# DRAM layout and load/store split of a hand-scheduled add-plus-GELU kernel

A Trainium2 kernel in Tile, reviewed for correctness before it was run.

## The reference

~~~python
import numpy as np
def setup_inputs():
    batch, dim = 1024, 4096
    return {
        "x": np.random.randn(batch, dim).astype(np.float32),
        "y": np.random.randn(batch, dim).astype(np.float32),
    }
def reference(x: np.ndarray, y: np.ndarray) -> np.ndarray:
    z = x + y
    return (0.5 * z * (1 + np.tanh(np.sqrt(2 / np.pi) * (z + 0.044715 * z ** 3)))).astype(np.float32)
import numpy as _np_drawn
_drawn = setup_inputs
def setup_inputs():
    _np_drawn.random.seed(135702034)
    return _drawn()
~~~

## The kernel before

This version passed the check below.

~~~python
from contextlib import ExitStack
import concourse.bass as bass
import concourse.tile as tile
from concourse import bass_utils, mybir
from concourse._compat import with_exitstack
def begin_early(nc, count):
    head, body = (b.instructions for b in nc.main_func.blocks[:2])
    SP = mybir.EngineType.SP
    moved = [i for i in body if i.engine == SP and isinstance(i, mybir.InstDMACopy)][:count]
    assert not any(i.sync_info and i.sync_info.on_wait for i in moved)
    assert all(i.regs_accessed() == ((), ()) for i in moved)
    at = next(k for k, i in enumerate(head) if i.engine == SP)
    for k, i in enumerate(moved):
        body.remove(i)
        head.insert(at + k, i)
def wait_late(nc):
    body, end = (b.instructions for b in nc.main_func.blocks[1:3])
    last = [i for i in body if isinstance(i, mybir.InstDMACopy)][-1]
    (sem,) = [u.id for u in last.sync_info.on_update]
    all_done = end[0]
    reset = next(i for i in end if isinstance(i, mybir.InstDrain) and i.is_reset_sema)
    at = end.index(reset)
    clear = end[at + 1]
    first, stop = reset.reset_range_start, reset.reset_range_stop
    assert all_done.engine == mybir.EngineType.SP and reset.engine == mybir.EngineType.Pool
    assert isinstance(clear, mybir.InstISA) and clear.engine == mybir.EngineType.Pool
    waits = all_done.sync_info.on_wait
    (its,) = [w for w in waits if w.id == sem]
    end[0] = mybir.InstDrain(
        name=all_done.name, engine=all_done.engine, debug=all_done.debug, is_reset_sema=False,
        sync_info=mybir.SyncInfo(on_wait=[w for w in waits if w.id != sem], on_update=[]),
    )
    parts = []
    for f, e in ((first, sem), (sem + 1, stop)):
        if f < e:
            nc.gpsimd.sem_clear(range(f, e))
            parts.append(nc.cur_bb.bb.instructions.pop())
    end[at + 1 : at + 2] = parts
    end.append(
        mybir.InstEventSemaphore(
            name=clear.name, engine=mybir.EngineType.Activation, debug=clear.debug,
            sync_info=mybir.SyncInfo(
                on_wait=[its],
                on_update=[
                    mybir.SyncUpdate(
                        sync_type="semaphore", id=sem, ant_name=its.ant_name,
                        update_mode="sem-sub-imm", update_value=its.wait_value,
                    )
                ],
            ),
        )
    )
@with_exitstack
def kernel_body(
    ctx: ExitStack,
    tc: tile.TileContext,
    x: bass.AP,
    y: bass.AP,
    out: bass.AP,
):
    nc = tc.nc
    P = nc.NUM_PARTITIONS
    fp32 = mybir.dt.float32
    act = mybir.ActivationFunctionType
    N, D = x.shape
    assert N % P == 0
    TOT = N // P * D
    xv, yv, ov = (a.rearrange("(p n) d -> p (n d)", p=P) for a in (x, y, out))
    HALF = TOT // 2
    xloads = [HALF, HALF]
    yloads = [16384, 16384]
    stores = [16384, 16384]
    chunks = [1024, 1024] + [2048] * 7 + [512, 1536] + [2048] * 6 + [1024, 512, 512]
    copies = {2: 0, 3: 2048, 4: 0, 5: 2048, 6: 0, 9: 0, 10: 512, 11: 2048}
    on_vector = [0, 1, 2, 3, 4, 5, 6, 9, 10, 11, 13, 14, 15, 16, 17, 18, 19]
    on_gpsimd = [7, 8, 12]
    on_scalar = [("copy", c) for c in (2, 3, 4, 5, 6)] + [("gelu", 0), ("gelu", 1)] + [("copy", c) for c in (9, 10, 11)] + [("gelu", c) for c in range(2, 20)]
    held = {7: 1}
    def ranges(sizes):
        ends = [sum(sizes[: i + 1]) for i in range(len(sizes))]
        assert ends[-1] == TOT
        return [(e - f, e) for e, f in zip(ends, sizes)]
    xr, yr, sr, cr = (ranges(r) for r in (xloads, yloads, stores, chunks))
    C = len(cr)
    assert sorted(on_vector + on_gpsimd) == list(range(C))
    assert sorted(c for what, c in on_scalar if what == "gelu") == list(range(C))
    def over(rs, lo, hi):
        return [i for i, (a, b) in enumerate(rs) if a < hi and b > lo]
    pool_sb = ctx.enter_context(tc.tile_pool(name="xz", bufs=1))
    pool_y = ctx.enter_context(tc.tile_pool(name="y", bufs=1))
    pool_ps = ctx.enter_context(tc.tile_pool(name="ps", bufs=1, space=bass.MemoryType.PSUM))
    one = pool_sb.tile([P, 992], fp32, tag="one", name="one")
    zt = pool_sb.tile([P, TOT], fp32, tag="z", name="z")
    yt = pool_y.tile([P, HALF], fp32, tag="y", name="y")
    ps = pool_ps.tile([P, 4096], fp32, tag="ps", name="ps")
    adds = {}
    def in_psum(c):
        a, b = cr[c]
        return ps[:, copies[c] : copies[c] + b - a]
    def load_x(i):
        a, b = xr[i]
        nc.sync.dma_start(out=zt[:, a:b], in_=xv[:, a:b])
    def load_y(i):
        a, b = yr[i]
        o = a % HALF
        nc.sync.dma_start(out=yt[:, o : o + b - a], in_=yv[:, a:b])
    def store(i):
        a, b = sr[i]
        nc.sync.dma_start(out=ov[:, a:b], in_=zt[:, a:b])
    def copy(c):
        a, b = cr[c]
        nc.scalar.copy(out=in_psum(c), in_=zt[:, a:b])
    def add(c):
        a, b = cr[c]
        o = a % HALF
        eng = nc.gpsimd if c in on_gpsimd else nc.vector
        first = in_psum(c) if c in copies else zt[:, a:b]
        ins = eng.tensor_add(out=zt[:, a:b], in0=first, in1=yt[:, o : o + b - a])
        adds[c] = ins.ins
        if c in held:
            tc.add_manual_dep(
                ins.ins,
                adds[held[c]].name,
                mybir.DependencyInfo(mybir.DependencyClass.Sync, mybir.DependencyReason.DATA),
                reason="GpSimd's adds run beside VectorE adds that read one operand from PSUM",
            )
    def gelu(c):
        a, b = cr[c]
        nc.scalar.activation(out=zt[:, a:b], in_=zt[:, a:b], func=act.Gelu_apprx_tanh)
    def earlier_user(c):
        lo, hi = copies[c], copies[c] + chunks[c]
        before = [k for k in copies if k < c and copies[k] < hi and copies[k] + chunks[k] > lo]
        return [(add, k) for k in before]
    sp = [(load_y, i) for i in over(yr, 0, HALF)] + [(load_x, 0), (load_x, 1)]
    sp += [(load_y, i) for i in over(yr, HALF, TOT)]
    sp += [(store, i) for i in range(len(stores))]
    pool = [(add, c) for c in on_gpsimd]
    dve = [(add, c) for c in on_vector]
    acts = [(gelu if what == "gelu" else copy, c) for what, c in on_scalar]
    needs = {
        load_x: lambda i: [],
        load_y: lambda i: [(add, c) for c in over(cr, yr[i][0] - HALF, yr[i][1] - HALF)],
        copy: lambda c: [(load_x, i) for i in over(xr, *cr[c])] + earlier_user(c),
        add: lambda c: [(load_x, i) for i in over(xr, *cr[c])]
        + [(load_y, i) for i in over(yr, *cr[c])]
        + [(copy, k) for k in copies if k == c]
        + [(add, k) for h, k in held.items() if h == c],
        gelu: lambda c: [(add, c)],
        store: lambda i: [(gelu, c) for c in over(cr, *sr[i])],
    }
    queues = [sp, pool, acts, dve]
    done = set()
    with tc.manual_schedule():
        nc.vector.memset(one[:, :1], 0.0)
        nc.scalar.activation(out=one[:, :1], in_=one[:, :1], func=act.Gelu_apprx_tanh)
        while any(queues):
            moved = False
            for q in queues:
                while q and all(n in done for n in needs[q[0][0]](q[0][1])):
                    fn, arg = q.pop(0)
                    fn(arg)
                    done.add((fn, arg))
                    moved = True
                    if q is not sp:
                        break
            assert moved, [q[:1] for q in queues]
    ctx.close()
    tc.close()
    tc.compile()
    begin_early(nc, 2)
    wait_late(nc)
_INS = ['x', 'y']
_OUTS = [((1024, 4096), 'float32')]
def kernel(**inputs):
    import numpy as _np
    import concourse.bacc as _bacc
    import concourse.tile as _tile
    from concourse import mybir as _mybir
    from concourse.bass_utils import run_bass_kernel_spmd as _run
    nc = _bacc.Bacc("TRN2", target_bir_lowering=False, num_devices=1)
    arrays, args = {}, []
    for name in _INS:
        a = _np.ascontiguousarray(inputs[name])
        if a.dtype.kind in "iu":
            a = a.astype(_np.int64)
        arrays[f"in_{name}_dram"] = a
        args.append(nc.dram_tensor(f"in_{name}_dram", a.shape, _mybir.dt.from_np(a.dtype), kind="ExternalInput").ap())
    for i, (shape, dtype) in enumerate(_OUTS):
        dt = _mybir.dt.from_np(_np.dtype(dtype))
        args.append(nc.dram_tensor(f"out_{i}_dram", shape, dt, kind="ExternalOutput").ap())
    with _tile.TileContext(nc) as tc:
        kernel_body(tc, *args)
    r = _run(nc, [arrays], core_ids=[0])
    got = tuple(r.results[0][f"out_{i}_dram"] for i in range(len(_OUTS)))
    return got[0]
~~~

## The change

The kernel computes tanh-approximated GELU of `x + y` with a hand-written order for each engine. This version cuts the first half of each array into a 704-column piece and a 15680-column piece. It also lays DRAM out as three contiguous blocks, so that every transfer reads or writes one unbroken region. Both first-half `y` loads are now the ones started early in the entry block, and the large first-half store is issued ahead of the small one.

~~~diff
--- before.py
+++ after.py
@@ -64,13 +64,21 @@
     act = mybir.ActivationFunctionType
     N, D = x.shape
     assert N % P == 0
     TOT = N // P * D
-    xv, yv, ov = (a.rearrange("(p n) d -> p (n d)", p=P) for a in (x, y, out))
+    blocks = [(704, 16384), (16384, TOT), (0, 704)]
+    def rows(array, lo, hi):
+        flat, at = array.rearrange("n d -> (n d)"), 0
+        for f, e in blocks:
+            if f <= lo and hi <= e:
+                own = flat[P * at : P * (at + e - f)].rearrange("(p c) -> p c", p=P)
+                return own[:, lo - f : hi - f]
+            at += e - f
+        raise AssertionError((lo, hi))
     HALF = TOT // 2
-    xloads = [HALF, HALF]
-    yloads = [16384, 16384]
-    stores = [16384, 16384]
+    xloads = [704, 15680, HALF]
+    yloads = [704, 15680, HALF]
+    stores = [704, 15680, HALF]
     chunks = [1024, 1024] + [2048] * 7 + [512, 1536] + [2048] * 6 + [1024, 512, 512]
     copies = {2: 0, 3: 2048, 4: 0, 5: 2048, 6: 0, 9: 0, 10: 512, 11: 2048}
     on_vector = [0, 1, 2, 3, 4, 5, 6, 9, 10, 11, 13, 14, 15, 16, 17, 18, 19]
     on_gpsimd = [7, 8, 12]
@@ -98,16 +106,16 @@
         a, b = cr[c]
         return ps[:, copies[c] : copies[c] + b - a]
     def load_x(i):
         a, b = xr[i]
-        nc.sync.dma_start(out=zt[:, a:b], in_=xv[:, a:b])
+        nc.sync.dma_start(out=zt[:, a:b], in_=rows(x, a, b))
     def load_y(i):
         a, b = yr[i]
         o = a % HALF
-        nc.sync.dma_start(out=yt[:, o : o + b - a], in_=yv[:, a:b])
+        nc.sync.dma_start(out=yt[:, o : o + b - a], in_=rows(y, a, b))
     def store(i):
         a, b = sr[i]
-        nc.sync.dma_start(out=ov[:, a:b], in_=zt[:, a:b])
+        nc.sync.dma_start(out=rows(out, a, b), in_=zt[:, a:b])
     def copy(c):
         a, b = cr[c]
         nc.scalar.copy(out=in_psum(c), in_=zt[:, a:b])
     def add(c):
@@ -130,11 +138,10 @@
     def earlier_user(c):
         lo, hi = copies[c], copies[c] + chunks[c]
         before = [k for k in copies if k < c and copies[k] < hi and copies[k] + chunks[k] > lo]
         return [(add, k) for k in before]
-    sp = [(load_y, i) for i in over(yr, 0, HALF)] + [(load_x, 0), (load_x, 1)]
-    sp += [(load_y, i) for i in over(yr, HALF, TOT)]
-    sp += [(store, i) for i in range(len(stores))]
+    sp = [(load_y, 0), (load_y, 1), (load_x, 0), (load_x, 1), (load_x, 2), (load_y, 2)]
+    sp += [(store, i) for i in (1, 0, 2)]
     pool = [(add, c) for c in on_gpsimd]
     dve = [(add, c) for c in on_vector]
     acts = [(gelu if what == "gelu" else copy, c) for what, c in on_scalar]
     needs = {
~~~

## The check

The check is the build for the chip, then a run in the instruction-level simulator with its race detector on. The run must end, and the outputs must be finite and agree with the reference within bounds. The ways it can end:

A. it passes
B. a data race: two accesses to the same memory (SBUF, PSUM or DRAM) that nothing orders, a PSUM bank conflict among them
C. a semaphore race: a wait that different increments can meet, or an increment or clear that is not ordered with a wait and can change what the wait sees
D. deadlock or hang: instructions wait on each other for ever, whether the build finds the cycle, the simulator stops, or the run times out
E. NaN or inf turns up in an output or on the way
F. wrong values: finite, but they differ from the reference by more than the check allows
G. a read of memory that was never written or still holds another tile's data, or an access out of bounds
H. the build refuses the kernel: no space, an operand or instruction that the hardware rules do not allow, or a check of the builder such as low-precision accumulation
I. the chip stops the program with an error

## The review, before the run

**DRAM mapping.** `TOT` is 32768 and `HALF` is 16384. `rows` places columns 704..16384 at flat offset 0, columns 16384..32768 at 128·15680, and columns 0..704 at 128·32064. The widths 15680 + 16384 + 704 sum to 32768, so the blocks tile the array with no gap or overlap. The three DMA ranges equal the three blocks, so the `AssertionError` is unreachable. `x`, `y` and `out` share the mapping and the operation is elementwise, so the permutation cancels. Stores to `out` are disjoint.

**Transfer shapes.** Rows are 2816, 62720 and 65536 bytes over 128 partitions. The old version already moved 65536-byte rows. Descriptor counts are far below any limit.

**`yt` and `zt` ranges.** `o = a % HALF` gives 0, 704 and 0, so the first two `y` loads fill `yt` exactly and the third replaces it. Chunk 0 (0..1024) straddles column 704, so `add(0)` needs `load_y` 0 and 1 and `load_x` 0 and 1. `over(xr, *cr[c])` and `over(yr, *cr[c])` return both pieces, so all four loads are traced before the add. Tile then derives the waits from the overlaps. Every other chunk lies inside one piece. No byte is read unwritten.

**Reuse of `yt`.** For `load_y(2)`, `needs[load_y]` gives columns 0..16384, which is adds 0 to 8. For pieces 0 and 1 the range is at or below zero and the list is empty. Tile adds the WAR and WAW waits on SP.

**Queue order.** SP traces y0, y1, x0, x1, x2, then y2 after adds 0–8. It then traces stores 1, 0, 2. Store 1 needs gelus 0–8 and store 0 needs only gelu 0. Neither is needed by compute, so no cycle arises. The PSUM `copies` table, the `held` edge and the engine lists are unchanged.

**`begin_early(nc, 2)`.** It now moves y0 and y1 instead of y0 and x0. Both write the same tile in disjoint columns (0..704 and 704..16384), so neither should carry a wait. The assertion on `on_wait` would fire only if overlap tracking were per tile. The chunked adds and GELUs working in place on `zt` rely on range tracking.

**Least trusted place: semaphore reuse with `wait_late`.** There were six DMAs and now there are nine, against eight HWDGE lanes in Tile. With round-robin assignment the last store shares lane 0 with `load_y(0)`, one of the moved loads.
- That semaphore gets 16 + 16 = 32, so the final drain's wait should carry 32.
- `wait_late` reads the value instead of assuming it. ACT waits for `its` and subtracts `its.wait_value`, which leaves zero. The same semaphore is cut out of Pool's `sem_clear` range.
- VectorE's wait for 16 before `add(0)` precedes the second increment. That add feeds gelu 0 on ACT, later gelus follow in ACT order, and store 2 waits for the last of them.
- Any SP wait on lane 0 before `load_y(2)` comes earlier in SP's program than store 2.
- ACT's subtraction follows store 2's completion, so it follows all of these waits. GpSimd adds 7 and 8 read only columns above 704, so they wait on other lanes.
- The reset drain's range still includes this semaphore while the store is in flight, as before, but its value is now 16 rather than 0. This matters only if the drain itself clears semaphores. In that case the separate `sem_clear` would be redundant.
- The unpacking `(its,)` needs one wait on the lane in `end[0]`. Nothing else observes store 2, so that wait must be there.

**Wait count.** `add(0)` now waits on four DMA semaphores where it waited on two. Tile generates and legalises the waits, and the final drain already carried several.

**Space.** `zt` takes 128 KiB, `yt` 64 KiB and `one` 3968 bytes per partition, which is unchanged and fits. PSUM use is still the full 16 KiB.

**Numerics.** The per-element arithmetic is identical, so the error is that of the passing version.

Chances: A 0.85, B 0.02, C 0.04, D 0.03, E 0.005, F 0.01, G 0.01, H 0.03, I 0.005.

Forecast: A

## The result

The version passed the check. It also gave the right result on a Trainium2 chip.

## Why

**Layout.** All three transfers of a kind go through `rows`. The blocks `(704, 16384)`, `(16384, TOT)` and `(0, 704)` start at flat offsets 0, 128·15680 and 128·32064. Their widths add up to 32768, so together they cover the 1024×4096 array once.

DRAM elements now sit at other partitions and columns of SBUF than before. That does no harm, because `x`, `y` and `out` share one mapping and every operation is elementwise. Using the old `rearrange` for the stores alone would have put finite but wrong values in most places. A load or store range crossing a block edge would have raised the `AssertionError` at build.

**The chunk across the new cut.** Chunk 0 covers columns 0 to 1024, while the pieces meet at 704. The line `[(load_x, i) for i in over(xr, *cr[c])]` and its `yr` counterpart return two loads each, so four loads are traced before `add(0)`.

The `needs` table sets only the order of tracing. Tile derives the waits from the overlapping ranges traced so far. With only piece 0 listed, an add traced before piece 1 would have read columns 704 to 1024 with no earlier write to wait for. In this code SP's queue traces its first five loads before any add in any case.

**Reuse of `yt`.** `load_y(2)` overwrites all of `yt`. Its `needs` entry spans columns 0 to 16384, which are chunks 0 to 8, and the queue holds the load until those adds are traced. Tile can then make the transfer wait for them, two of which run on GpSimd. Tracing it before one of them would have made that add read second-half `y`.

**The early loads.** `begin_early(nc, 2)` takes the first two SP transfers in the body, now `load_y` 0 and 1. They write columns 0..704 and 704..16384 of one tile. The build passed, so the assertion on `on_wait` held and neither load waits on the other. An overlap of even one column should have given the second load a wait, and the build would have stopped there.

**The last store's semaphore.** The kernel went from six transfers to nine, and Tile has eight hardware-DMA lanes. Nine transfers cannot have nine separate lanes, so at least two share one. If lanes go round in turn, the last store shares with `load_y(0)`.

`wait_late` fixes neither the lane nor the count. It finds the semaphore through `last.sync_info.on_update`, moves the existing wait from the final drain to ACT, and subtracts `its.wait_value`. With a shared lane that value would be 32 and the semaphore would return to zero. In that case a literal 16 would have let ACT go on before the store landed and left 16 behind.

The two transfers are also ordered, under that lane assignment. `add(0)` waits for `load_y(0)`, `gelu(0)` follows `add(0)`, and later GELUs follow on ACT. `store(2)` waits for GELUs 9 to 19, so the two increments of 16 are never in flight together. The Trainium skill's "DMA: Bandwidth & Descriptors" warns of wrong early waits when two transfers in flight share a semaphore.

**What stays open.** No build listing is shown, so the lane assignment, the value in `its.wait_value` and the exact waits on `add(0)` are inferred. The slips above were not run. The passing result shows that no fault appeared, not which ordering edge was the necessary one. No timing is given, so whether the split helps is not settled.

## On a chip

Here the chip run is reported and gave the right result. One right run does not rule out a race. The point to watch is how increments from several DMA engines interleave when transfers in flight share a semaphore: the Trainium skill's "DMA: Bandwidth & Descriptors" reports stale data seen on trn2 in that case. The argument above that no such overlap can happen here rests on the code's order and on an inferred lane assignment.

## The review in hindsight

The forecast of A was right. The most useful step was counting transfers: "There were six DMAs and now there are nine, against eight HWDGE lanes in Tile." It exposed a likely consequence of the change that the diff does not show. The review then answered it with a line: "`wait_late` reads the value instead of assuming it."

It also checked that chunk 0 straddles column 704 and that all four loads are traced before the add, which is a place where a cut off the chunk grid can fail.

One statement was loose. The value on the semaphore during the reset drain, "its value is now 16 rather than 0", depends on round-robin lanes, which the review itself named as a condition and which nothing shown confirms. With the store in flight the count may also already be above 16, because the DMA engines add their increments one by one. The remark on whether the reset drain itself clears semaphores was likewise argued and not proved. Neither affected the outcome.

## What to carry to other kernels

When transfers are split, recount them against the DMA semaphores available, and check that any code editing the compiled instructions reads wait values and semaphore ids instead of fixing them. Where two transfers share a semaphore and a wait counts only the first, show that the first has been waited for before the second is issued. When a load boundary no longer falls on a compute chunk boundary, list every piece the straddling chunk touches. When an elementwise kernel permutes its DRAM layout, check that every full-size input and output uses the same mapping.
